# A change to a kernel

A Trainium2 kernel in Tile. Each change is traced through the code before it is run; then its result is given, and at the end why.

## The inputs

From the reference program:

~~~python
D_MODEL = 1024
BATCH = 1
SEQ = 1024
DEPTH = 1
DEC_BATCH = 8
DEC_SEQ = 8
PAST_LEN = 8192
PAGE_SIZE = 128
N_META = 16
RW_HEADS = 8
RW_HD = 64
D_RW = RW_HEADS * RW_HD
RW_W_LORA = 64
RW_A_LORA = 64
RW_G_LORA = 128
RW_SHIFT_W = 3 * D_RW + RW_W_LORA + RW_A_LORA + RW_G_LORA
RW_GN_EPS = 64e-5
ML_HEADS = 4
ML_HD = 128
D_ML = ML_HEADS * ML_HD
CONV_W = 4
ML_CHUNK = 64
ML_IN_W = 4 * D_ML + 2 * ML_HEADS
ML_GN_EPS = 1e-5
N_IN = RW_SHIFT_W + ML_IN_W + 2 * D_MODEL
D_FF = 4 * D_MODEL
RMS_EPS = 1e-6
kernel_name = "rwkv7_mlstm_gated_hybrid_step"
F32 = jnp.float32
_first_inputs = setup_inputs
_narrow_inputs = setup_inputs
~~~

## The kernel

This version passes the check below. Parts that the changes do not touch are left out, as marked.

~~~python
import math
from contextlib import ExitStack
import concourse.bass as bass
import concourse.tile as tile
from concourse import mybir
from concourse._compat import with_exitstack
F32 = mybir.dt.float32
F32R = mybir.dt.float32r
I32 = mybir.dt.int32
AF = mybir.ActivationFunctionType
ALU = mybir.AluOpType
AX = mybir.AxisListType
PSUM = bass.MemoryType.PSUM
# ... lines 14 to 21 left out
TU = TP + TS
# ... lines 23 to 26 left out
G = 3
# ... lines 28 to 40 left out
LATE = ("ident", "b_eps", "b_one")
P_MU, P_W0, P_A0, P_KK, P_KA, P_RK, P_GG, P_GB = 0, 14, 18, 22, 26, 30, 34, 38
P_CW, P_CB, P_MG, P_PRE1, P_POST1, P_PRE2, P_POST2, P_N = 42, 74, 82, 86, 94, 102, 110, 118
def _constants():
# ... lines 45 to 54 left out
    istk = (t[:, None] == col(64)[None, :]) * 1.0
    parts["istk"] = istk
    c = col(64)
    strict = (c[None, :] < t[:, None]) * 1.0
    same = (c[None, :] // 8 == t[:, None] // 8) * 1.0
# ... lines 60 to 62 left out
    parts["m2"] = incl
    parts["m2s"] = incl * same
# ... lines 65 to 79 left out
    off, at = {}, 0
    names = list(LATE) + [k for k in parts if k not in LATE]
    for k in names:
        off[k] = (at, parts[k].shape[1])
        at += parts[k].shape[1]
# ... lines 85 to 93 left out
def tile_hybrid_trunk_step(ctx, tc, x_prompt, x_sample, st_S, st_shift, st_C, st_n, st_m, st_conv,
# ... lines 95 to 99 left out
    _, _, OFF = _constants()
# ... lines 101 to 132 left out
    V = nc.vector
    PO = nc.gpsimd
    mm = nc.tensor.matmul
    NL = sum(OFF[k][1] for k in LATE)
    Cl = cp.tile([128, NL], F32, name="Cl")
    Ct = kp.tile([128, cst.shape[1] - NL], F32, name="Ct")
    K = {k: (Cl[:, a:a + n] if k in LATE else Ct[:, a - NL:a - NL + n]) for k, (a, n) in OFF.items()}
    ident, onesbd, ones = K["ident"], K["onesbd"], K["ones"]
# ... lines 141 to 153 left out
        V.tensor_scalar(out=y.bitcast(I32), in0=x.bitcast(I32), scalar1=-0.5, scalar2=1585603007.0, op0=ALU.mult, op1=ALU.add)
        c = 0.375 ** -2
        stt(t, y, -0.5 * c, y, ALU.mult, ALU.mult)
        V.tensor_tensor(out=t, in0=t, in1=x, op=ALU.mult)
        stt(y, t, 1.5, y, ALU.add, ALU.mult)
        stt(t, y, c, y, ALU.mult, ALU.mult)
        V.tensor_tensor(out=t, in0=t, in1=x, op=ALU.mult)
# ... lines 161 to 173 left out
    def wsplit(raw, wp, eng=None):
        hi = wp.tile(list(raw.shape), F32R, tag="hi", name="hi")
        nc.scalar.copy(out=hi, in_=raw)
# ... lines 177 to 181 left out
        for k in range(0, nk, step):
            PO.tensor_tensor(out=lo[:, k:k + step], in0=raw[:, k:k + step], in1=hi[:, k:k + step].bitcast(F32), op=ALU.subtract)
# ... lines 184 to 188 left out
    def gemm(ps, steps, n):
        last = len(steps) - 1
        for i, (wh, wl, xh, xl) in enumerate(steps):
# ... lines 192 to 211 left out
    def evac_to(R, lead, seg):
        end = lead + TP
        rs = R[:, end:end + 8 * seg].rearrange("p (q s) -> p q s", s=seg)
        def evac(i, a, n, ps):
            m = min(n, TP - a)
            nc.scalar.copy(out=R[:, lead + a:lead + a + m], in_=ps[:, :m])
            if m < n:
                nc.scalar.copy(out=rs[:, :, seg - 8:seg], in_=ps[:, m:n].rearrange("p (q t) -> p q t", t=8))
# ... lines 220 to 226 left out
        tiles = U_TILES
# ... lines 228 to 276 left out
    def shift_block(c0, b, zt):
        h = {}
        def begin():
            R = zr.tile([128, 1136], F32, tag="R", name="R", bufs=2)
# ... lines 281 to 319 left out
    with banks(s=4, m=2), ExitStack() as st:
        sp = st.enter_context(tc.tile_pool(name="st", bufs=1))
        xp = st.enter_context(tc.tile_pool(name="xp", bufs=3))
        one = sp.tile([1, 128], F32, name="one")
# ... lines 324 to 326 left out
        tiles, raws = [], []
# ... lines 328 to 347 left out
        for src, at, n_ in ((rw_mu, P_MU, 14), (rw_w0, P_W0, 4), (rw_a0, P_A0, 4), (rw_k_k, P_KK, 4),
# ... lines 349 to 354 left out
            dma(out=pr[at:at + n_], in_=src.rearrange("l (n p) -> (l n) p", p=128))
# ... lines 356 to 363 left out
        def norm(i):
# ... lines 365 to 368 left out
            act(out=ls[:n, i:i + 1], in_=ss[:n, i:i + 1], func=AF.Ln, scale=1.0 / D, bias=K["b_eps"][:n])
# ... lines 370 to 377 left out
        def turn_in(i, hf):
# ... lines 379 to 383 left out
            pv = ps.rearrange("p (k t) -> p k t", k=4)[:, :, :n]
# ... lines 385 to 387 left out
            for a_, e_ in cuts:
                nc.scalar.copy(out=U(0, kk, a_, e_ - a_), in_=pv[:, :, a_ - a:e_ - a])
            for a_, e_ in cuts:
                V.tensor_tensor(out=U(1, kk, a_, e_ - a_), in0=pv[:, :, a_ - a:e_ - a], in1=U(0, kk, a_, e_ - a_).bitcast(F32),
# ... lines 392 to 449 left out
    def wup_load(j):
        raw = lo_p.tile([128, 2, 128], F32, tag="wur", name="wur", bufs=1)
        for i, w in enumerate((rw_w_up, rw_a_up)):
# ... lines 453 to 455 left out
        nc.scalar.copy(out=wup[j][0], in_=raw)
        PO.tensor_tensor(out=wup[j][1], in0=raw, in1=wup[j][0].bitcast(F32), op=ALU.subtract)
    wup_load(0)
    dma(out=GUP, in_=rw_g_up[0])
    def spill(c0, dst, skip, gate=False):
        h = {}
        def begin():
            t_ = h["t"] = zr.tile([128, TU], F32, tag="R", name="gst", bufs=2)
            def ev(i, a, n, ps):
                if gate:
                    act(out=t_[:, a:a + n], in_=ps, func=AF.Tanh, scale=0.5)
                else:
                    nc.scalar.copy(out=t_[:, a:a + n], in_=ps)
            return ev
        return Block(c0, begin, lambda: dma(out=dst, in_=h["t"][:, skip:]), skip=skip)
    def ml_spill(n, h):
        skip = NMETA if n == 3 else 0
        mscr[n, h] = dp.tile([128, TU - skip], F32, name=f"mscr{n}{h}")
        return spill(1792 + 512 * n + 128 * h, mscr[n, h], skip)
    fill = [spill(3848 + 128 * b, gscr[b], NMETA, True) for b in range(16)]
    ml_blocks = [(n, h) for h in range(4) for n in (2, 3)] + [(n, h) for h in range(4) for n in (0, 1)]
    mscr = {}
    for n, h in ml_blocks[:NFILL - 16]:
        fill.append(ml_spill(n, h))
    for j in range(4):
        for g in range(6):
            if g == 0 and j:
                pair_block(j, 2)
                queue.append(None)
            for _ in range(FILLS[g] + (2 if j == 3 and g == 5 else 0)):
                if fill:
                    queue.append(fill.pop(0))
            if g == 5 and j < 3:
                pair_block(j + 1, 0)
                pair_block(j + 1, 1)
                queue.append(None)
    queue.extend(fill)
    rwk.enter_context(tc.manual_schedule(engines={mybir.EngineType.PE}))
    ZWA = Zs[0, "v"]
    for cs in (slice(0, 192), slice(192, TZ)):
        act(out=ZWA[0:64, cs], in_=ZWA[0:64, cs], func=AF.Tanh)
        for i, s, o in ((0, slice(0, 64), slice(64, 128)), (1, slice(64, 128), slice(0, 64))):
            nc.scalar.copy(out=Z2[s, i, cs], in_=ZWA[s, cs])
            V.tensor_tensor(out=Z2[o, i, cs], in0=ZWA[s, cs], in1=Z2[s, i, cs].bitcast(F32), op=ALU.subtract)
    act(out=SG, in_=SG, func=AF.Tanh, scale=0.5)
    V.tensor_scalar(out=SG, in0=SG, scalar1=0.5, scalar2=0.5, op0=ALU.mult, op1=ALU.add)
    gp = rwk.enter_context(tc.tile_pool(name="gp", bufs=1))
    bd = {n: gp.tile([128, G, 2, 64], F32, name="bd" + n) for n in ("a", "b", "x")}
    bd["k"] = [gp.tile([128, G, 2, 64], F32, name=f"bdk{i}") for i in range(2)]
    ATb = gp.tile([128, G, 2, 2, 64], F32, name="ATb")
    KB = gp.tile([128, G, 3, 64], F32, name="KB")
    LMS = [gp.tile([128, G, 65], F32, name=f"LM{i}") for i in range(3)]
    for t_ in LMS:
        PO.memset(t_[:, :, 0:1], 1.0)
    RBs = [gp.tile([128, G, 2, 64], F32, name=f"RB{i}") for i in range(2)]
    Vb = gp.tile([128, 2, 64], F32, name="Vb")
    bdL = gp.tile([128, 4, 2, 64], F32, name="bdL")
    Sq = gp.tile([128, 8, 128], F32, name="Sq")
    CVB = gp.tile([128, 130], F32, name="CVB")
    PO.memset(CVB, 0.0)
    for h in range(2):
        PO.tensor_scalar(out=CVB[64 * h:64 * h + 64, 65 * h:65 * h + 64], in0=K["istk"][64 * h:64 * h + 64],
                         scalar1=1.0, scalar2=-1.0 / 64, op0=ALU.mult, op1=ALU.add)
        PO.memset(CVB[64 * h:64 * h + 64, 65 * h + 64:65 * h + 65], 1.0 / 64)
    for t_ in [bdL, Vb, ATb] + [bd[n] for n in "abx"] + bd["k"]:
        PO.memset(t_, 0.0)
    V.tensor_copy(out=KB[:, :, 0, :], in_=K["istk"].unsqueeze(1).broadcast_to([128, G, 64]))
    for t_ in RBs:
        V.tensor_copy(out=t_[:, :, 1, :], in_=K["istk"].unsqueeze(1).broadcast_to([128, G, 64]))
    HP = [slice(0, 64), slice(64, 128)]
    HQ = [slice(0, 32), slice(64, 96)]
    QZ = gp.tile([128, 32 * G], F32, name="QZ")
    PO.memset(QZ, 0.0)
    obr = gp.tile([128, 128], F32R, name="obr")
    V.tensor_copy(out=obr, in_=onesbd)
    def g3(ap):
        return ap.rearrange("p (c t) -> p c t", c=G)
    NG = NSLOT // G
    ndr = [dp.tile([128, 16 * G], F32, name=f"ndr{i}") for i in range(4 * NG)]
    c3 = lambda ps_: ps_[:, :GC].rearrange("p (c x) -> p c x", c=G)
    b3 = lambda ap: ap.unsqueeze(1).broadcast_to([128, G, 64])
    def pcopy(out, in_):
        PO.tensor_scalar(out=out, in0=in_, scalar1=1.0, scalar2=0.0, op0=ALU.mult, op1=ALU.add)
    v3 = lambda ps_: ps_[:, :128 * G].rearrange("p (c x) -> p c x", c=G)
    flat = lambda t_: t_.rearrange("p h t -> p (h t)")
    def head_sum(ps, x, hi, lo, eng):
        hr, xr = hi.bitcast(F32R), lo.bitcast(F32R)
        nc.scalar.copy(out=hr, in_=x)
        eng.tensor_tensor(out=xr, in0=x, in1=hi, op=ALU.subtract)
        return lambda: [mm(ps(), lhsT=obr, rhs=t_, start=(y == 0), stop=(y == 1)) for y, t_ in enumerate((hr, xr))]
    def tl(n, sh=(GC,), bufs=1):
        return gp.tile([128] + list(sh), F32, tag=n, name=n, bufs=bufs)
    def hmm(o, l, r_, **kw):
        for s in HP:
            mm(o[s], lhsT=l[s], rhs=r_[s], **kw)
    def masked(out, in0, nm, w, smp):
# ... lines 552 to 560 stand in the diff
        smp = g == NG - 1
        st["smp"] = smp
        Z = [Zs[j, n] for n in "rkv"]
        cs = slice(GC * g, GC * g + GC)
        zr, zk, zv = Z[0][:, cs], Z[1][:, cs], Z[2][:, cs]
        js = slice(128 * j, 128 * j + 128)
        pc = lambda p0: PRM[:, p0 + j:p0 + j + 1]
        par = g % 2
        bk, RB = bd["k"][par], RBs[par]
        st["bk"], st["RB"] = bk, RB
        sq = tl("sq")
        act(out=sq, in_=zk, func=AF.Square, scale=pc(P_KK))
        pk = bank("a")
        mm(pk[:, 0:2], lhsT=sq[:, 0:128], rhs=onesbd[:, 0:128:64], start=True, stop=True)
        mm(pk[:, 2:4], lhsT=sq[:, 64:192], rhs=onesbd[:, 0:128:64], start=True, stop=True)
        rho = tl("rho", (4,))
        for h, s in enumerate(HP):
            V.tensor_scalar(out=rho[s, 1:3], in0=pk[64:, h:4:2], scalar1=1e-24, scalar2=None, op0=ALU.max)
            V.tensor_scalar(out=rho[s, 0:1], in0=pk[:64, h:h + 1], scalar1=1e-24, scalar2=None, op0=ALU.max)
        V.reciprocal(out=rho[:, :G], in_=rho[:, :G])
        ps = bank("a")
        for i in range(2):
            for x in range(2):
                mm(ps[:, GC * i:GC * i + GC], lhsT=wup[j][x][:, i], rhs=Z2[:, i, cs], start=(x == 0), stop=(x == 1))
        wa = tl("wa", (2, GC))
        act(out=wa[:, 0], in_=ps[:, 0:GC], func=AF.Tanh, scale=0.5, bias=PRH[:, P_W0 + j:P_W0 + j + 1])
        act(out=wa[:, 1], in_=ps[:, GC:2 * GC], func=AF.Tanh, scale=0.5, bias=PRH[:, P_A0 + j:P_A0 + j + 1])
        q0 = 4 * (g - 4)
        if q0 >= 0:
            for h, s in enumerate(HP):
                dma(out=bdL[s, :, h, :], in_=st_S[0, q0:q0 + 4, 2 * j + h].rearrange("q v k -> v q k"))
        yield
        V.tensor_scalar(out=wa, in0=wa, scalar1=0.5, scalar2=0.5, op0=ALU.mult, op1=ALU.add)
        tw, ta = wa[:, 0], wa[:, 1]
        cc = tl("cc")
        V.tensor_tensor_scan(out=cc, data0=K["rms" if smp else "rm"], data1=tw, initial=0.0, op0=ALU.mult, op1=ALU.add)
        li = tl("li")
        lt = LMS[(j * NG + g) % 3]
        st["lam"] = lam = lt[:, :, 1:65]
        if smp:
            PO.tensor_tensor(out=tw, in0=cc, in1=tw, op=ALU.subtract)
            lx = g3(tl("lx"))
            act(out=lx, in_=g3(tw), func=AF.Exp, scale=-DECAY)
        else:
            lx = lt[:, :, 0:64]
        act(out=lam, in_=g3(cc), func=AF.Exp, scale=-DECAY)
        act(out=li, in_=cc, func=AF.Exp, scale=DECAY)
        bt = tl("bt")
        V.scalar_tensor_tensor(out=bt, in0=zk, scalar=pc(P_KK), in1=ta, op0=ALU.mult, op1=ALU.mult)
        at = tw
        V.scalar_tensor_tensor(out=g3(at), in0=g3(zk), scalar=NKK[:, j:j + 1], in1=lx, op0=ALU.mult, op1=ALU.mult)
        for h, s in enumerate(HP):
            nc.scalar.copy(out=bd["a"][s, :, h, :], in_=g3(at)[s])
        V.tensor_tensor(out=KB[:, :, 2, :], in0=g3(bt), in1=g3(li), op=ALU.mult)
        act(out=ta, in_=ta, func=AF.Identity, scale=pc(P_KA), bias=OKA[:, j:j + 1])
        V.tensor_tensor(out=ta, in0=ta, in1=zk, op=ALU.mult)
        V.tensor_tensor(out=KB[:, :, 1, :], in0=g3(ta), in1=g3(li), op=ALU.mult)
        PO.tensor_tensor(out=RB[:, :, 0, :], in0=g3(zr), in1=lam, op=ALU.mult)
        for h, s in enumerate(HP):
            nc.scalar.copy(out=bd["b"][s, :, h, :], in_=KB[s, :, 2, :])
        for h, s in enumerate(HP):
            nc.scalar.copy(out=bk[s, :, 1 - h, :], in_=KB[s, :, 1, :])
        yield
        X1 = tl("X1", (G, 192), bufs=2)
        for c0, n in ((0, 2), (2, 1)):
            ps = bank("a")
            for c in range(c0, c0 + n):
                mm(ps[:, 192 * (c - c0):192 * (c - c0) + 192], lhsT=flat(bd["a"][:, c]), rhs=flat(KB[:, c]), start=True, stop=True)
            for c in range(c0, c0 + n):
                V.scalar_tensor_tensor(out=X1[:, c], in0=ps[:, 192 * (c - c0):192 * (c - c0) + 192], scalar=rho[:, c:c + 1],
                                       in1=K["m1s" if smp and c == 2 else "m1"], op0=ALU.mult, op1=ALU.mult)
        st["X1"] = X1
        nd4 = tl("bt", (G, 4, 16))
        V.tensor_tensor(out=nd4.rearrange("p c b s -> p c (b s)"), in0=X1[:, :, 128:192], in1=b3(K["m16"]), op=ALU.mult)
        nd = tl("nd", (G, 16))
        V.tensor_reduce(out=nd, in_=nd4.rearrange("p c b s -> p c s b"), axis=AX.X, op=ALU.add)
        scr = ndr[j * NG + g]
        dma(out=scr, in_=nd.rearrange("p c s -> p (c s)"))
        NR = tl("NR", (16, G, 16))
        dma(out=NR.rearrange("p t c s -> p (t c s)"),
            in_=scr.rearrange("(b t) x -> b (t x)", b=8).unsqueeze(1).broadcast_to([8, 16, 256 * G]))
        st["NR"] = NR
        yield
        ps = bank("a")
# ... lines 645 to 657 stand in the diff
        ps = bank("a")
        for c in range(G):
            mm(ps[:, 128 * c:128 * c + 128], lhsT=flat(bd["b"][:, c]), rhs=flat(RB[:, c]), start=True, stop=True)
        V.scalar_tensor_tensor(out=ta, in0=zr, scalar=pc(P_RK), in1=ta, op0=ALU.mult, op1=ALU.mult)
        MB = tl("MB", (G, 128), bufs=2)
        masked(MB, v3(ps), "m2", 64, smp)
        nc.scalar.copy(out=MB[:, :, 64:128], in_=v3(ps)[:, :, 64:128])
        st["MB"] = MB
        yield
        ps = bank("a")
        mm(ps[:, 0:GC], lhsT=onesbd, rhs=ta, start=True, stop=True)
        mm(ps[:, GC:2 * GC], lhsT=GUP[:, js], rhs=SG[:, cs], start=True, stop=True)
        bv, gg = tl("bv", bufs=3), tl("gg", bufs=3)
        V.tensor_tensor(out=bv, in0=ps[:, 0:GC], in1=zv, op=ALU.mult)
        nc.scalar.copy(out=gg, in_=ps[:, GC:2 * GC])
        st["bv"], st["gg"] = bv, gg
        if q0 >= 0:
            ps = bank("a")
            for q in range(4):
                nc.tensor.transpose(ps[:, 128 * q:128 * q + 128], bdL[:, q].rearrange("p h k -> p (h k)"), ident)
            nc.scalar.copy(out=Sq[:, q0:q0 + 4].rearrange("p q x -> p (q x)"), in_=ps)
        yield
    def stage_b(j, g, st):
        X1, NR = st["X1"], st["NR"]
        x = tl("x", (G, 16))
        tmp = tl("tmp", (G, 16))
        V.tensor_copy(out=x, in_=K["xi"].unsqueeze(1).broadcast_to([128, G, 16]))
        for s in range(15):
            n = 15 - s
            V.tensor_tensor(out=tmp[:, :, :n], in0=NR[:, s + 1:16, :, s].rearrange("p t c -> p c t"),
                            in1=x[:, :, s:s + 1].broadcast_to([128, G, n]), op=ALU.mult)
            V.tensor_tensor(out=x[:, :, s + 1:16], in0=x[:, :, s + 1:16], in1=tmp[:, :, :n], op=ALU.add)
        XC, QC, XT = tl("XC", (G, 64)), tl("QC", (G * 32,)), tl("XT", (G, 64))
        V.tensor_tensor(out=XC.rearrange("p c (b t) -> p c b t", b=4), in0=x.unsqueeze(2).broadcast_to([128, G, 4, 16]),
                        in1=K["m16"].rearrange("p (b t) -> p b t", b=4).unsqueeze(1).broadcast_to([128, G, 4, 16]), op=ALU.mult)
        odd = lambda ap: ap.rearrange("p (b d) -> p b d", d=32)[:, :, 16:]
        V.transpose(out=XT, in_=XC)
        yield
        ps = bank("b")
        for c in range(G):
            for s in HP:
                mm(ps[s, 32 * c:32 * c + 32], lhsT=X1[s, c, 128:192], rhs=odd(XC[s, c]), start=True, stop=True)
        p4 = lambda t_: t_.rearrange("p (c b d) -> p c b d", c=G, d=16)
        V.tensor_tensor(out=p4(QC), in0=p4(ps[:, :32 * G]), in1=odd(K["mw32"]).unsqueeze(1).broadcast_to([128, G, 2, 16]), op=ALU.mult)
        yield
        ps = bank("b")
        for c in range(G):
            hmm(ps[:, 32 * c:32 * c + 32], XT[:, c], QC[:, 32 * c:32 * c + 32], start=True, stop=True)
        xv = XC.rearrange("p c (b d) -> p c b d", d=32)[:, :, :, 16:]
        V.tensor_tensor(out=xv, in0=p4(ps[:, :32 * G]), in1=xv, op=ALU.add)
        V.transpose(out=XT, in_=XC)
        for h, s in enumerate(HP):
            nc.scalar.copy(out=bd["x"][s, :, h, :], in_=XC[s])
        yield
        ps = bank("b")
        for c in range(G):
            for s, q in zip(HP, HQ):
                mm(ps[q, 32 * c:32 * c + 32], lhsT=X1[s, c, 128:160], rhs=XC[s, c, 32:], start=True, stop=True)
        for i, q in enumerate(HQ):
            V.tensor_copy(out=QZ[q], in_=ps[q, :32 * G])
        yield
        ps = bank("b")
        for c in range(G):
            for s, q in zip(HP, HQ):
                mm(ps[q, 32 * c:32 * c + 32], lhsT=XT[s, c, :32], rhs=QZ[s, 32 * c:32 * c + 32], start=True, stop=True)
        for h, q in enumerate(HQ):
            V.tensor_copy(out=bd["x"][q, :, h, 32:], in_=ps[q, :32 * G].rearrange("p (c d) -> p c d", c=G))
        yield
        ps = bank("b")
        for c in range(G):
            mm(ps[:, 128 * c:128 * c + 128], lhsT=flat(bd["x"][:, c]), rhs=X1[:, c, 0:128], start=True, stop=True)
        pv = ps[:, :128 * G].rearrange("p (c a t) -> p c a t", c=G, a=2)
        at = ATb.rearrange("p c a h t -> p c (a h) t")
        nc.scalar.copy(out=at[HP[0], :, 0::3], in_=pv[HP[0]])
        V.tensor_copy(out=at[HP[1], :, 1:3], in_=pv[HP[1]])
        yield
    def stage_c(j, g, st, SS_):
        smp, RB, MB, Vs, lam, bk = (st[k] for k in ("smp", "RB", "MB", "Vs", "lam", "bk"))
        m = G - smp
        pc = lambda p0: PRM[:, p0 + j:p0 + j + 1]
        f1, f2 = sbank(), sbank()
        for c in range(G):
            mm(f1[:, 128 * c:128 * c + 128], lhsT=flat(ATb[:, c, 0]), rhs=MB[:, c], start=True, stop=True)
        for c in range(G):
            o = f2[:, 128 * c:128 * c + 128]
            mm(o, lhsT=flat(bk[:, c]), rhs=flat(RB[:, c]), start=True, stop=False)
            mm(o, lhsT=flat(ATb[:, c, 1]), rhs=MB[:, c], start=False, stop=True)
        f1v = f1[:, :128 * G].rearrange("p (c a t) -> p c a t", c=G, a=2)
        f2v = f2[:, :128 * G].rearrange("p (c a t) -> p c a t", c=G, a=2)
        GH, MR = tl("GH", (G, 2, 64)), tl("MR", (G, 2, 64))
        bm = lambda n, s: K[n][s, :64].unsqueeze(1).broadcast_to([64, m, 64])
        for h, s in enumerate(HP):
            o = HP[1 - h]
            V.tensor_tensor(out=GH[s, :m, h], in0=f1v[s, :m, 1], in1=bm("istk", s), op=ALU.add)
            nc.scalar.copy(out=GH[o, :m, h], in_=f2v[o, :m, 1])
        for h, s in enumerate(HP):
            o = HP[1 - h]
            V.tensor_tensor(out=MR[s, :m, h], in0=f1v[s, :m, 0], in1=RB[s, :m, 0, :], op=ALU.add)
            V.tensor_tensor(out=MR[o, :m, h], in0=f2v[o, :m, 0], in1=bm("m2", o), op=ALU.mult)
        if smp:
            hq, rq_, mq = tl("hq", (64,)), tl("rq", (64,)), tl("mq", (64,))
            nc.scalar.copy(out=hq, in_=f2v[:, 2, 1])
# ... lines 760 to 772 stand in the diff
            sm_ = {}
            def smp_head(hf):
                qs = slice(4 * hf, 4 * hf + 4)
                tq = K["tq"][:, qs].unsqueeze(2).broadcast_to([128, 4, 64])
                r4 = lambda ap: ap.unsqueeze(1).broadcast_to([128, 4, 64])
                B8, dgl, H8, Gc = q4("smpB"), q4("smpD"), q4("smpH"), q4("smpG")
                V.tensor_tensor(out=B8, in0=r4(MB[:, 2, 64:128]), in1=tq, op=ALU.mult)
                PO.tensor_tensor(out=dgl, in0=r4(K["istk"]), in1=le[:, qs, 7:8].broadcast_to([128, 4, 64]), op=ALU.mult)
                PO.tensor_tensor(out=H8, in0=r4(hq), in1=tq, op=ALU.mult)
                ps = sbank()
                f4 = lambda ap: ap.rearrange("p q k -> p (q k)")
                mm(ps[:, 0:256], lhsT=flat(ATb[:, 2, 0]), rhs=f4(B8), start=True, stop=True)
                mm(ps[:, 256:512], lhsT=onesbd, rhs=f4(dgl), start=True, stop=True)
                V.tensor_tensor(out=Gc, in0=ps[:, 0:256].rearrange("p (q k) -> p q k", q=4), in1=r4(K["istk"]), op=ALU.add)
                lamb = q4("smpB")
                nc.scalar.copy(out=f4(lamb), in_=ps[:, 256:512])
                sm_["t"] = (H8, Gc, lamb)
            def smp_tail(hf):
                H8, Gc, lamb = sm_["t"]
                ps = cbank()[:, :256]
                f4 = lambda ap: ap.rearrange("p q k -> p (q k)")
                mm(ps, lhsT=flat(Vb), rhs=f4(H8), start=True, stop=False)
                for q in range(4):
                    mm(ps[:, 64 * q:64 * q + 64], lhsT=Sq[:, 4 * hf + q], rhs=Gc[:, q], start=False, stop=(q == 3))
                So = q4("smpD")
                V.tensor_tensor(out=f4(So), in0=ps, in1=f4(lamb), op=ALU.mult)
                dma(out=o_sS[0, 4 * hf:4 * hf + 4, 2 * j:2 * j + 2].rearrange("q h v k -> (h v) q k"), in_=So)
        yield
        py = sbank()
        late = []
        for c in range(G):
            sl = G * g + c
# ... lines 805 to 823 stand in the diff
        if smp:
            yo = py[:, 128:192]
            mm(yo, lhsT=flat(Vb), rhs=mq, start=True, stop=False)
            for q in range(8):
                mm(yo[:, 8 * q:8 * q + 8], lhsT=Sq[:, q], rhs=rq_[:, 8 * q:8 * q + 8], start=False, stop=(q == 7))
            smp_head(0)
            yield
        y0 = 64 if g == 0 else 0
        ny = GC - y0
        ys = st["ys"] = tl("ys", bufs=2)
        nc.scalar.copy(out=ys[:, :ny], in_=py[:, y0:GC])
        if smp:
            smp_tail(0)
            yield
            smp_head(1)
            yield
            smp_tail(1)
            ps = cbank()
            Sf = tl("Sf", (64,))
            V.tensor_scalar(out=Sf, in0=S[:, :64], scalar1=S[:, 64:65], scalar2=None, op0=ALU.add)
            nc.tensor.transpose(ps[:64, :128], Sf, ident)
            So = tl("dg", (G, 64))
            V.tensor_copy(out=So[:64, :2].rearrange("p h k -> p (h k)"), in_=ps[:64, :128])
            dma(out=o_pS[0, 0, 2 * j:2 * j + 2].rearrange("h v k -> v h k"), in_=So[:64, :2])
        yield
    def stage_d(j, g, st):
        ys, bv, gg = st["ys"], st["bv"], st["gg"]
        pc = lambda p0: PRM[:, p0 + j:p0 + j + 1]
        y0 = 64 if g == 0 else 0
        ny = GC - y0
        if st["smp"]:
            pc_ = sbank()
            mm(pc_[:, :64], lhsT=K["cent"], rhs=ys[:, 128:192], start=True, stop=True)
            nc.scalar.copy(out=ys[:, 128:192], in_=pc_[:, :64])
        c0 = y0 // 64
        sq = tl("sqd", (G, 64))
        act(out=sq[:, c0:].rearrange("p c t -> p (c t)"), in_=ys[:, :ny], func=AF.Square)
        sv = sq[:, c0:].rearrange("p c t -> p (c t)")
        sr = head_sum(lambda: pv_[:, :ny], sv, tl("nt")[:, :ny], tl("yo")[:, :ny], PO)
        yield
        sv = sq[:, c0:].rearrange("p c t -> p (c t)")
        pv_ = cbank()
        sr()
        V.tensor_scalar(out=sv, in0=pv_[:, :ny], scalar1=1.0 / 64, scalar2=RW_EPS, op0=ALU.mult, op1=ALU.add)
        yield
        dg, nt = tl("dg"), tl("nt")
        newton(dg[:, :ny], sv, nt[:, :ny])
        yield
        yo = tl("yo")
        V.scalar_tensor_tensor(out=yo[:, :ny], in0=ys[:, :ny], scalar=pc(P_GG), in1=dg[:, :ny], op0=ALU.mult, op1=ALU.mult)
        V.scalar_tensor_tensor(out=yo[:, :ny], in0=yo[:, :ny], scalar=pc(P_GB), in1=bv[:, y0:GC], op0=ALU.add, op1=ALU.add)
        V.tensor_tensor(out=yo[:, :ny], in0=yo[:, :ny], in1=gg[:, y0:GC], op=ALU.mult)
        dma(out=yscr[j][:, GC * g + y0 - 64:GC * g + GC - 64], in_=yo[:, :ny])
        yield
    ORDER = (('c', 7), ('a', 0), ('c', 7), ('b', 3), ('c', 6), ('a', 6), ('c', 0), ('c', 9), ('d', 1), ('a', 0), ('b', 8), ('b', 4), ('b', 3), ('d', 0), ('a', 0), ('b', 6), ('e', 4), ('d', 0), ('e', 10), ('a', 0), ('b', 8), ('a', 0))
    ORDER_B = (('c', 6), ('a', 0), ('p', 68), ('b', 0), ('c', 15), ('c', 6), ('d', 0), ('a', 11), ('c', 0), ('c', 2), ('b', 0), ('a', 0), ('b', 7), ('b', 1), ('b', 4), ('d', 0), ('a', 0), ('e', 4), ('a', 0), ('b', 15), ('a', 1), ('e', 10), ('d', 0))
    ORDER_A = (('a', 39), ('a', 3), ('a', 6), ('a', 0), ('a', 7), ('a', 13))
    def run_step(gens, order, units, smp=False):
        todo = [(x, w) for x, w in order if x in gens or x == "p" or (x == "e" and smp)]
        tot = sum(w for _, w in todo)
        did = acc_ = 0
        for x, w in todo:
            next(gens.get("c" if x == "e" else x, iter(())), None)
            acc_ += w
            want = units * acc_ // tot
            pull(want - did)
            did = want
        for x in "dcba":
            for _ in gens.get(x, ()):
                pull(2)
    steps = [(j, g) for j in range(4) for g in range(NG)]
    NS = len(steps)
    sts = {st_: {} for st_ in steps}
    SS_ = {}
    blocks(2)
    mix_all()
    blocks(1)
    mix_all()
    for i in range(NS + 3):
        gens = {}
        for x, f, d in (("d", stage_d, 3), ("c", stage_c, 2), ("b", stage_b, 1)):
            if 0 <= i - d < NS:
                k = steps[i - d]
                gens[x] = f(*k, sts[k], SS_) if x == "c" else f(*k, sts[k])
# ... lines 908 to 947 left out
    rp = mls.enter_context(tc.tile_pool(name="rp", bufs=1))
# ... lines 949 to 953 left out
    PO.memset(SCE, 1.0)
# ... lines 955 to 957 left out
    rq = rt.enter_context(tc.tile_pool(name="rq", bufs=1))
    RST = rq.tile([4, TU], F32, name="RST")
    dma(out=RST, in_=rows_in[:, :TU])
    ib = rq.tile([4, 2], F32, name="ib")
    dma(out=ib[:, 0:1], in_=ml_i_bias.rearrange("l h -> h l"))
    dma(out=ib[:, 1:2], in_=ml_f_bias.rearrange("l h -> h l"))
    m0 = rq.tile([4, 8], F32, name="m0")
    dma(out=m0, in_=st_m[0].rearrange("q h -> h q"))
    IG = rq.tile([4, TU], F32, name="IG")
    FG = rq.tile([4, TU], F32, name="FG")
    LF = rq.tile([4, TU], F32, name="LF")
    MT = rq.tile([4, TU], F32, name="MT")
    GR = rq.tile([4, TU], F32, name="GR")
    E2 = rq.tile([68, TU], F32, name="E2")
    smp8 = lambda t_: t_[:, TP:TU].rearrange("p (q t) -> p q t", t=8)
    tiles = [{} for _ in range(4)]
# ... lines 974 to 981 left out
    def conv_block(n, h):
        b = 4 * n + h
        st = {}
        cw = lambda t_: PRH[:, P_CW + 8 * t_ + b:P_CW + 8 * t_ + b + 1]
        def begin():
            R = st["R"] = zr.tile([128, 1136], F32, tag="R", name="R", bufs=2)
            st["acc"] = rp.tile([128, TU], F32, tag="acc", name="acc")
            st["out"] = None if (n, h) in CSP else mtile(h, n)
            copy, rs = evac_to(R, 3, 11)
            st["rs"] = rs
            V.memset(R[:, 0:3], 0.0)
            V.tensor_copy(out=rs[:, :, 0:3], in_=CVT[:, b].rearrange("p (q c) -> p q c", c=3))
            def evac(i, a, n_, ps):
                copy(i, a, n_, ps)
                conv(a, n_, ps)
            return evac
        def conv(a, n_, src):
            R, rs, acc, out = st["R"], st["rs"], st["acc"], st["out"]
# ... lines 1000 to 1013 left out
        def done():
            V.tensor_copy(out=CO[:, b, 0:3], in_=st["R"][:, TP:TP + 3])
            V.tensor_copy(out=CO[:, b, 3:27].rearrange("p (q c) -> p q c", c=3), in_=st["rs"][:, :, 8:11])
            if (n, h) in CSP:
                t_, acc = st["R"][:, :TU], st["acc"]
# ... lines 1019 to 1024 left out
    def vo_load(h):
# ... lines 1026 to 1029 left out
        PO.tensor_scalar(out=oT, in0=oT, scalar1=1.0, scalar2=None, op0=ALU.add)
    sk = PRH[:, P_CW:P_CW + 32].rearrange("p (t b) -> p t b", b=8)[:, :, 4:8]
    V.tensor_scalar(out=sk, in0=sk, scalar1=128.0 ** -0.5, scalar2=None, op0=ALU.mult)
    sk = PRH[:, P_CB + 4:P_CB + 8]
    V.tensor_scalar(out=sk, in0=sk, scalar1=128.0 ** -0.5, scalar2=None, op0=ALU.mult)
    queue.extend([conv_block(0, 0), conv_block(1, 0), conv_block(0, 3)])
    wr = wp.tile([128, 8, 36], F32, tag="raw", name="wr", bufs=1)
    PO.memset(wr, 0.0)
# ... lines 1038 to 1040 left out
    nc.scalar.copy(out=wh[:, :, 0:36], in_=wr)
    PO.tensor_tensor(out=wh[:, :, 64:100], in0=wr, in1=wh[:, :, 0:36].bitcast(F32), op=ALU.subtract)
    nc.scalar.copy(out=wh[:, :, 36:64], in_=wr[:, :, 4:32])
    blocks(1)
    for a, n in U_TILES:
        ps = gbank()
# ... lines 1047 to 1056 left out
    act(out=LF, in_=LF, func=AF.Ln, bias=K["b_one"][:4])
    V.scalar_tensor_tensor(out=LF, in0=FG, scalar=0.0, in1=LF, op0=ALU.min, op1=ALU.subtract)
    BT = FG
    V.tensor_tensor_scan(out=BT, data0=RST, data1=LF, initial=0.0, op0=ALU.mult, op1=ALU.add)
    V.tensor_tensor(out=GR, in0=IG, in1=BT, op=ALU.subtract)
    tm = rq.tile([4, 8], F32, name="tm")
    V.tensor_tensor(out=tm, in0=smp8(LF)[:, :, 0], in1=m0, op=ALU.add)
    V.tensor_tensor(out=smp8(IG)[:, :, 0], in0=smp8(IG)[:, :, 0], in1=tm, op=ALU.max)
    V.memset(smp8(LF)[:, :, 0], NEG)
    V.tensor_tensor_scan(out=MT, data0=LF, data1=IG, initial=0.0, op0=ALU.add, op1=ALU.max)
    AR = IG
    V.tensor_tensor(out=AR, in0=BT, in1=MT, op=ALU.subtract)
    dma(out=adr, in_=AR)
    PO.memset(E2, 0.0)
    V.tensor_copy(out=E2[0:4, 0:16], in_=AR[:, 0:16])
    V.tensor_tensor(out=E2[0:4, 16:TP].rearrange("p (c t) -> p c t", t=128), in0=AR[:, 16:TP].rearrange("p (c t) -> p c t", t=128),
                    in1=MT[:, 15:15 + SEQ].rearrange("p (c t) -> p c t", t=128)[:, :, 0:1].broadcast_to([4, 8, 128]), op=ALU.add)
    V.tensor_tensor(out=smp8(E2[0:4]), in0=smp8(AR), in1=m0.unsqueeze(2).broadcast_to([4, 8, 8]), op=ALU.add)
    act(out=E2[0:4], in_=E2[0:4], func=AF.Exp)
    act(out=E2[32:36], in_=MT, func=AF.Exp, scale=-1.0)
    nc.scalar.copy(out=E2[64:68], in_=GR)
    for c0 in (0, 5):
        ps = sbank()
# ... lines 1080 to 1085 left out
    ps = sbank()
# ... lines 1087 to 1090 left out
    V.tensor_copy(out=DEC, in_=ps[:, :64].rearrange("p (h c) -> p h c", h=4))
# ... lines 1092 to 1095 left out
    def mlstm_head(h, tail):
        qF, kF, vF, oT = [mtile(h, n) for n in range(4)]
        tl = lambda n, sh, bufs=1: mp.tile([128] + list(sh), F32, tag=n, name=n, bufs=bufs)
        Kt, Vx = tl("Kt", (9, 128)), tl("Vx", (9, 130))
        K9, V9 = tl("K9", (128,), 2), tl("V9", (130,), 2)
        PO.memset(Vx[:, :, 128:129], 1.0)
        PO.memset(V9[:, 128:129], 1.0)
        GA = tl("GA", (TU,))
        dma(out=GA, in_=adr[h:h + 1].broadcast_to([128, TU]))
        def tok(src, dst, d9):
            for c0 in (1, 5):
# ... lines 1107 to 1110 left out
                nc.scalar.copy(out=dst[:, c0:c0 + 4, :128], in_=ps.rearrange("p (c x) -> p c x", c=4))
                yield
            ps = sbank()
            for i, (c, d) in enumerate(((0, dst[:, 0]), (9, d9))):
                a, n = CH[c]
                nc.tensor.transpose(ps[:n, 128 * i:128 * i + 128], src[:, a:a + n], ident)
            for i, (c, d) in enumerate(((0, dst[:, 0]), (9, d9))):
# ... lines 1118 to 1138 left out
        def finish(Hn, m, cidx):
# ... lines 1140 to 1142 left out
            at = lambda d, i: d[:, i:i + 1]
# ... lines 1144 to 1147 left out
            for i, x in enumerate(hv):
                act(out=x, in_=x, func=AF.Identity, scale=at(d1, i), accum_out=at(d0, i))
            V.tensor_scalar(out=d0, in0=d0, scalar1=-1.0 / 128, scalar2=None, op0=ALU.mult)
            hs = tl("hs", (128,))
            for i, x in enumerate(hv):
                act(out=hs, in_=x, func=AF.Square, bias=at(d0, i), accum_out=at(d1, i))
# ... lines 1154 to 1156 left out
            for i, x in enumerate(hv):
                act(out=x, in_=x, func=AF.Identity, scale=at(d2, i), bias=at(d0, i))
# ... lines 1159 to 1169 left out
        def states(c0, m, A, Cx):
            n = CH[c0][1]
            kw = tl("kw", (4, 128))
            V.tensor_tensor(out=kw[:n, :m], in0=Kt[:n, c0:c0 + m], in1=A[:n, :m, n - 1:n].broadcast_to([n, m, 128]), op=ALU.mult)
# ... lines 1174 to 1200 left out
        A0, _ = scores(0, 1, K["mmin"])
        A, Pm = scores(1, 4, K["mmin"])
# ... lines 1203 to 1210 left out
        A, Pm2 = scores(5, 4, K["mmin"])
        yield
        C0 = tl("C0", (8, 130))
        for q0 in (0, 4):
# ... lines 1215 to 1217 left out
            nc.scalar.copy(out=C0[:, q0:q0 + 4, :128], in_=ps.rearrange("p (q x) -> p q x", q=4))
            yield
        nT = NTT.rearrange("p (q h) -> p q h", h=4)[:, :, h]
        V.tensor_copy(out=C0[:, :, 128], in_=nT)
        Hns = {1: tl("Hn", (4, 130)), 5: tl("Hm", (5, 130))}
        PO.memset(Hns[5][64:, 4], 0.0)
# ... lines 1224 to 1228 left out
        A9, P9 = scores(9, 1, K["mmins"])
        qw = tl("qw", (576,))
        PO.memset(qw, 0.0)
        V.tensor_copy(out=qw.rearrange("p (q s) -> p q s", s=72)[:, :, 0:8], in_=smp8(qF))
# ... lines 1233 to 1236 left out
        ps = sbank()
# ... lines 1238 to 1242 left out
        V.tensor_tensor(out=Hns[5][:64, 4, :129], in0=ps[:64, 130:259], in1=ti[:64, :129], op=ALU.add)
        f2 = finish(Hns[5], 5, 5)
        next(f2)
        def rest():
# ... lines 1247 to 1254 left out
            PO.tensor_tensor(out=KM[:64], in0=K9[:64].unsqueeze(1).broadcast_to([64, 8, 128]), in1=wl8.unsqueeze(2).broadcast_to([64, 8, 128]), op=ALU.mult)
            dq = DEC[:, h, 8:16]
            PO.tensor_tensor(out=L, in0=L, in1=dq.unsqueeze(2).broadcast_to([128, 8, 128]), op=ALU.mult)
# ... lines 1258 to 1282 left out
    def y_split(src, dh, dl, n, eng=V):
        nc.scalar.copy(out=dh, in_=src)
# ... lines 1285 to 1295 left out
    def y_load(r0, r1):
        for i in range(r0, r1):
            yt = rp.tile([128, TU], F32, tag="acc", name="yt")[:, :TO]
            dma(out=yt, in_=yscr[i])
            y_split(yt, Y(0, i), Y(1, i), TO, PO if i % 2 else V)
# ... lines 1301 to 1330 left out
    def run_head(h, plan, hooks={}):
        prev = tails.pop() if tails else iter(())
        for i, _ in enumerate(mlstm_head(h, tails)):
# ... lines 1334 to 1338 left out
    def y_start():
# ... lines 1340 to 1342 left out
        for i in range(4):
            y_split(stg[i], Y(0, i), Y(1, i), TO, PO if i in YPO else V)
# ... lines 1345 to 1380 left out
    ps = sbank()
# ... lines 1382 to 1384 left out
    V.tensor_copy(out=no[:, :128], in_=ps[:32, :128])
    V.tensor_copy(out=no[:4, 128:], in_=ps[:4, 128:256])
# ... lines 1387 to 1407 left out
    for m in range(8):
# ... lines 1409 to 1415 left out
        for a, n in O_TILES:
# ... lines 1417 to 1419 left out
            (V if m > 5 else PO).tensor_tensor(out=gb[:, a:a + n], in0=ga[:, a:a + n], in1=gb[:, a:a + n], op=ALU.add)
# ... lines 1421 to 1435 left out
    dma(out=gam1, in_=post1.broadcast_to([128, D]))
    dma(out=gam2, in_=pre2.broadcast_to([128, D]))
# ... lines 1438 to 1446 left out
        V.tensor_scalar(out=v_, in0=v_, scalar1=1.0 / D, scalar2=1e-6, op0=ALU.mult, op1=ALU.add)
# ... lines 1448 to 1452 left out
        V.scalar_tensor_tensor(out=un[:n], in0=ACC[:n, i], scalar=r2[:n], in1=gam2[:n], op0=ALU.mult, op1=ALU.mult)
        un_[i] = un
    def pre_turn(i, un_):
        n, un = BL[i][1], un_.pop(i)
        for h in range(2):
# ... lines 1458 to 1461 left out
            pv = pt.rearrange("p (k t) -> p k t", k=4)[:, :, :n]
            ks = slice(4 * h, 4 * h + 4)
            uh, ul = [mgb[:, y, ks, i, :128] if i < 8 else mgb[:, y, ks, :, 128:] for y in range(2)]
            if i == 8:
                pv = pv.rearrange("p k (b c) -> p k b c", c=8)
            nc.scalar.copy(out=uh, in_=pv)
            V.tensor_tensor(out=ul, in0=pv, in1=uh.bitcast(F32), op=ALU.subtract)
# ... lines 1469 to 1471 left out
    late = ctx.enter_context(ExitStack())
    late.enter_context(tc.manual_schedule(engines={mybir.EngineType.PE}))
# ... lines 1474 to 1494 left out
    def post(i, n, ps, r):
        V.scalar_tensor_tensor(out=ACC[:n, i, 512:], in0=ps, scalar=r, in1=gam1[:n, 512:], op0=ALU.mult, op1=ALU.mult)
        V.scalar_tensor_tensor(out=ACC[:n, i, :512], in0=ACC[:n, i, :512], scalar=r, in1=gam1[:n, :512], op0=ALU.mult, op1=ALU.mult)
        PO.tensor_tensor(out=ACC[:n, i], in0=ACC[:n, i], in1=xts[i][:n], op=ALU.add)
# ... lines 1499 to 1502 left out
    for hf in range(2):
# ... lines 1504 to 1509 left out
        for p, (i, n) in enumerate(seq):
            if hf == 0 and p == 4:
                for t_, k in zip(mgt, (slice(0, 3), slice(3, 8, 2), slice(4, 7, 2))):
                    for y in range(2):
                        nc.scalar.copy(out=t_[:, :, 64 * y:64 * y + 64].rearrange("p k (b c) -> p k b c", c=8),
# ... lines 1515 to 1548 left out
            if p == 8:
                r = rstd(SS[:, 7:9, 0])
                for k, ps in enumerate((ps6, ps)):
# ... lines 1552 to 1573 left out
    for tile_ in O_TILES[:2]:
        for f, w in enumerate(wu):
# ... lines 1576 to 1581 left out
    for f, w in enumerate(wu):
# ... lines 1583 to 1595 left out
    stile = lambda: upp.tile([128, 4, 128], F32, tag="S", name="S", bufs=3)
    htile = lambda: upp.tile([128, 4, HQ2], F32, tag="H", name="H")
    def t_quads(q):
# ... lines 1599 to 1610 left out
        def fin_(n, x):
            nc.scalar.copy(out=Tv(n, 0), in_=x)
# ... lines 1613 to 1622 left out
    def operand(src):
# ... lines 1624 to 1626 left out
        nc.scalar.copy(out=t_[:, 0], in_=src)
        PO.tensor_tensor(out=t_[:, 1], in0=src, in1=t_[:, 0].bitcast(F32), op=ALU.subtract)
# ... lines 1629 to 1641 left out
        S = [stile() for _ in range(4)]
        ops = {1: operand(A[0][0]), 2: operand(A[0][1])}
        V.tensor_tensor(out=S[0], in0=A[1][0], in1=A[1][1], op=ALU.add)
        V.tensor_tensor(out=S[1], in0=S[0], in1=A[0][0], op=ALU.subtract)
        ops[6] = operand(S[1])
        ops[5] = operand(S[0])
        V.tensor_tensor(out=S[2], in0=A[0][0], in1=A[1][0], op=ALU.subtract)
        ops[7] = operand(S[2])
        V.tensor_tensor(out=S[3], in0=A[0][1], in1=S[1], op=ALU.subtract)
# ... lines 1651 to 1665 left out
    def pair(p, ops):
        X, H = {}, {}
        add = lambda o, ps, x: V.tensor_tensor(out=o, in0=ps, in1=x, op=ALU.add)
        for n in PORDER:
            for q in range(2):
                ps = gbank()[:, :HQ2]
                prod(n, ops[n], ps, q)
                if n == 1:
                    X[q] = upp.tile([128, HQ2], F32, tag="X", name="X", bufs=4)
                    H[q] = htile()
                    nc.scalar.copy(out=X[q], in_=ps)
# ... lines 1677 to 1710 left out
    late.close()
# ... lines 1712 to 1719 left out
    def h_load(f):
# ... lines 1721 to 1723 left out
        nc.scalar.copy(out=hi, in_=hr)
        V.tensor_tensor(out=lo, in0=hr, in1=hi.bitcast(F32), op=ALU.subtract)
        for y, src in enumerate((hi, lo)):
            for q in range(2):
                v = src[:, 544 * q:544 * q + 544]
                v = v.rearrange("p (u s c) -> p u s c", u=2, s=2) if f < NCONV else v.rearrange("p (s u c) -> p u s c", u=2, s=2)
                nc.scalar.copy(out=st_[:, 64 * y + 32 * q:64 * y + 32 * q + 32].rearrange("p (u s c) -> p u s c", u=2, s=2),
# ... lines 1731 to 1734 left out
        ps = gbank()[:n, :w]
# ... lines 1736 to 1738 left out
    def down_tail(fs, wd, cs):
        ps, hf = gbank(), cs.start // 512
        steps = [(f, w_[y]) for f, w_ in zip(fs, wd) for y in range(2)]
        for k, (f, w_) in enumerate(steps):
# ... lines 1743 to 1745 left out
    for g, fs in enumerate(groups):
        for f in fs:
            h_load(f)
        if g == 0:
            dma(out=gam3, in_=post2.broadcast_to([128, D]))
# ... lines 1751 to 1757 left out
        for i, n in BL:
            for cs in HALF:
                ps = down(fs, wd, i, n, cs) if i < 8 else down_tail(fs, wd, cs)
                if g == 0:
                    nc.scalar.copy(out=ACC[:, i, cs], in_=ps)
# ... lines 1763 to 1770 left out
    PO.tensor_tensor(out=ACC[:64, 8], in0=ACC[:64, 8], in1=lower, op=ALU.add)
    def add_part(i, n, cs, k):
        ps = down(fs, wd, i, n, cs) if i < 8 else down_tail(fs, wd, cs)
        V.tensor_tensor(out=ACC[:n, i, cs], in0=ps[:n], in1=ACC[:n, i, cs], op=ALU.add)
# ... lines 1775 to 1778 left out
        PO.tensor_tensor(out=ACC[:n, i, cs], in0=ACC[:n, i, cs], in1=gam3[:n, cs], op=ALU.mult)
    def final(i, n, cs, r):
        V.scalar_tensor_tensor(out=ACC[:n, i, cs], in0=ACC[:n, i, cs], scalar=r, in1=HT[:n, i, cs], op0=ALU.mult, op1=ALU.add)
# ... lines 1782 to 1784 left out
        V.scalar_tensor_tensor(out=nw[:, 2, :m], in0=SQ[:, p:p + m, 0], scalar=1e-6, in1=SQ[:, p:p + m, 1], op0=ALU.add, op1=ALU.add)
# ... lines 1786 to 1789 left out
    for p, (i, n) in enumerate(ends):
        for k, (a, b) in enumerate(((0, 512), (512, 1024)) if p < 8 else ((0, 512), (512, 832), (832, 1024))):
# ... lines 1792 to 1801 left out
    V.tensor_tensor(out=nw[:, 2, 1:2], in0=nw[:, 2, 1:2], in1=SQ[:, 9, 0:1], op=ALU.add)
# ... lines 1803 to 1805 left out
    PO.tensor_tensor(out=ACC[:, 6, 512:], in0=ACC[:, 6, 512:], in1=HT[:, 6, 512:], op=ALU.add)
# ... lines 1807 to 1819 left out
def kernel(**inputs):
# ... lines 1821 to 1835 left out
    for i, (shape, dtype) in enumerate(_OUTS):
# ... lines 1837 to 1843 left out
~~~

## The check

Each version is built for the chip and then run in the instruction-level simulator with its race detector on. The run must end, and the outputs must be finite and agree with the reference within bounds. A version can fail by a data race, a semaphore race, a deadlock, NaN or inf, wrong values, a read of memory that it has not written, or a refusal by the build. The simulator fills memory that was never written with NaN and refuses most reads of bytes that still belong to an earlier tile. Tile gives a tile its slot at its first write; tiles of one tag take their slots in the order in which the code first writes them, while other ready work may be reordered; a deadlock over slots is found when the kernel is built.

## Change 1, to the kernel above

~~~diff
--- before.py
+++ after.py
@@ -552,9 +552,6 @@
         for c0, n, m in ([(0, 2, nm), (2, 1, nm + "s")] if smp else [(0, G, nm)]):
             V.tensor_tensor(out=out[:, c0:c0 + n, :w], in0=in0[:, c0:c0 + n, :w],
                             in1=K[m][:, :w].unsqueeze(1).broadcast_to([128, n, w]), op=ALU.mult)
-    vst = {}
-    def vs_tile(j, g):
-        vst[j, g] = tl("Vs", (G, 2, 65), bufs=2)
     def stage_a(j, g, st):
         if g == 3 and j < 3:
             wup_load(j + 1)
@@ -645,13 +642,11 @@
         vw = 64 if smp else 65
         mm(ps[:, 0:130], lhsT=zv[:, 0:128], rhs=CVB, start=True, stop=True)
         mm(ps[:, 130:130 + 2 * vw], lhsT=zv[:, 64:192], rhs=ident if smp else CVB, start=True, stop=True)
-        if (j, g) not in vst:
-            vs_tile(j, g)
-        Vs = st["Vs"] = vst[j, g]
+        Vs = st["Vs"] = tl("Vs", (G, 65), bufs=3)
         for h, s in ((0, HP[1]), (1, HP[0])):
             ev = ps[64:, :260].rearrange("p (c v) -> p c v", v=65)[:, h:4:2] if not smp else ps[64:, 65 * h:65 * h + 65].unsqueeze(1)
-            nc.scalar.copy(out=Vs[s, 1:3 - smp, h], in_=ev)
-            nc.scalar.copy(out=Vs[s, 0, h], in_=ps[:64, 65 * h:65 * h + 65])
+            nc.scalar.copy(out=Vs[s, 1:3 - smp], in_=ev)
+            nc.scalar.copy(out=Vs[s, 0], in_=ps[:64, 65 * h:65 * h + 65])
             if smp:
                 nc.scalar.copy(out=Vb[s, h, :], in_=ps[64:, 130 + 64 * h:194 + 64 * h])
         yield
@@ -760,13 +755,16 @@
             V.tensor_tensor(out=rq_, in0=f1v[:, 2, 0], in1=RB[:, 2, 0, :], op=ALU.add)
             V.tensor_tensor(out=mq, in0=f2v[:, 2, 0], in1=K["m2s"][:, :64], op=ALU.mult)
         if g == 0:
+            SS_[j] = tl("St", (65,), bufs=3)
+            PO.memset(SS_[j], 0.0)
+        def both(out, vl, vr, sl, sr):
             for h, s in enumerate(HP):
-                PO.memset(Vs[s, 0, h], 0.0)
-        if not smp and (j, g + 1) not in vst:
-            vs_tile(j, g + 1)
-        def ymm(c, yo):
+                mm(out[s], lhsT=vl(h)[HP[1 - h]], rhs=vr(h)[HP[1 - h]], start=True, stop=False)
             for h, s in enumerate(HP):
-                mm(yo[s], lhsT=Vs[:, c, h, :64], rhs=MR[:, c, h], start=True, stop=True)
+                mm(out[s], lhsT=sl(h)[s], rhs=sr(h)[s], start=False, stop=True)
+        def ymm(c, yo, S0):
+            mr = lambda h: MR[:, c, h]
+            both(yo, lambda h: Vs[:, c, :64], mr, lambda h: S0[:, :64], mr)
         if smp:
             q4 = lambda n, i=None: tl(n, (4, 64))
             le = lam[:, 2].rearrange("p (q t) -> p q t", t=8)
@@ -805,19 +803,18 @@
             yo = py[:, 64 * c:64 * c + 64]
             if sl < NSLOT - 1:
                 pS = cbank()[:, :65]
-                for h, s in enumerate(HP):
-                    mm(pS[s], lhsT=GH[:, c, h], rhs=Vs[:, c, h], start=True, stop=True)
+                S0, gh = SS_[j], lambda h: GH[:, c, h]
+                both(pS, gh, lambda h: Vs[:, c], gh, lambda h: S0)
                 lc = lam[:, c, 63:64]
                 if smp and c == 1:
                     S = gp.tile([128, 65], F32, tag="S", name="S")
                     V.tensor_scalar(out=S, in0=pS, scalar1=lc, scalar2=None, op0=ALU.mult)
                 else:
-                    Vn, cn = (Vs, c + 1) if c < G - 1 else (vst[j, g + 1], 0)
-                    for h, s in enumerate(HP):
-                        V.tensor_scalar(out=Vn[s, cn, h], in0=pS[s], scalar1=lc[s], scalar2=None, op0=ALU.mult)
+                    SS_[j] = tl("St", (65,), bufs=3)
+                    V.tensor_scalar(out=SS_[j], in0=pS, scalar1=lc, scalar2=None, op0=ALU.mult)
                 for f in late:
                     f()
-                late = [lambda c=c, yo=yo: ymm(c, yo)] if sl else []
+                late = [lambda c=c, yo=yo, S0=S0: ymm(c, yo, S0)] if sl else []
                 yield
         for f in late:
             f()
~~~

### Trace

**1. The hunks.**
- Hunk 1 removes `vst` and `vs_tile`.
- Hunk 2 makes `Vs` a `[128, 3, 65]` tile, tag "Vs", `bufs=3`, allocated in `stage_a`. The ScalarE copies lose the `h` index.
- Hunk 3 adds the state tile "St", `[128, 65]`, `bufs=3`, zeroed by GpSimd at `g == 0`. It adds `both`, four matmuls with K=64. `ymm` now calls it on slices of `py`, an `sbank()`.
- Hunk 4 computes `pS`, a `cbank()`, through `both`. The new state goes into a fresh "St" tile by one VectorE op. The late lambda binds `S0`.

**2. Layout of `Vs`.** The loop is `for h, s in ((0, HP[1]), (1, HP[0]))`. Head 0's values land on partitions 64:128 and head 1's on 0:64, so head h sits at `HP[1 - h]`. Before, the state of head h filled `Vs[HP[h], c, h]` and the values filled the other half, giving one K=128 operand.

Now `both` reads `vl(h)[HP[1 - h]]` for values and `sl(h)[s]` for state. `GH[o, :m, h]` comes from `f2v` and is the values half. `GH[s, :m, h]` comes from `f1v` plus `istk` and is the state half. The two K=64 products sum to the old K=128 product for `pS`, and likewise for `ymm` with `MR`. The arithmetic agrees.

**3. Who writes each byte read.** For non-sample groups, `Vs[s, 1:3]` and `Vs[s, 0]` are written on both halves, shapes `[64, 2, 65]` and `[64, 65]`. For the sample group, `Vs[s, 1:2]` and `Vs[s, 0]` are written, and c=2 is not.

With `smp = g == NG - 1` and `NG = NSLOT // G`, c=2 gives `sl = 3g + 2`. `NSLOT` is left out, but `run` loops over `range(6)` groups and `m = G - smp` treat c=2 of the last group as the sample slot, which `if sl < NSLOT - 1` skips in the passing code as well; `GH[:, :2]` and `Vs[:, :2]` are the parts written and read.

`S0` at `g == 0`, c=0 is the `PO.memset(SS_[j], 0.0)` tile. Later ones are written whole by `V.tensor_scalar(out=SS_[j], in0=pS, ...)`, and `pS` is covered on both halves by `out[s]`. No unwritten read arises.

**4. Slots of "St".**
- g=0: A (memset). c=0 reads A and writes B, with no late call since `sl` = 0.
- c=1 reads B, writes C, and defers `ymm(1, B)`.
- c=2 reads C and writes D into A's slot, whose only reader is c=0's `pS`. Then `ymm(1, B)` runs.
- After the loop `ymm(2, C)` runs.
- g=1, c=0 reads D and writes E into B's slot, whose readers are already traced.
- A middle trip writes the new tile while the current state and the previous one (pending `ymm`) are live: three tiles, three slots.
- Last group: c=0 writes one "St", and c=1 writes tag "S". The next j's memset takes the slot of a tile two steps old.

One question remains: the write at trip c needs the slot of the state from trip c−2, read by `ymm(c-2)`. That was issued in trip c−1's `for f in late`, ahead of trip c's `pS` on the PE queue. No cycle forms.

**5. Slots of "Vs".** `stage_c` runs two steps behind `stage_a` (`("c", stage_c, 2)`). At step i, tiles i, i−1 and i−2 are live, and tile i−3 finished its readers at step i−1. `bufs=3` suffices. Space per partition: "Vs" goes from 2 × 1560 B to 3 × 780 B, and "St" adds 3 × 260 B, equal in total before padding.

**6. Accumulation flags in `both`.** Issue order for `pS`:
- m1: out 0:64, operands 64:128, start.
- m2: out 64:128, operands 0:64, start.
- m3: out 0:64, operands 0:64, accumulate.
- m4: out 64:128, operands 64:128, accumulate.

The Trainium skill, "PSUM — Partial Sum Buffer", states that a first matmul clears the written-bits over the bank only on the quadrants it writes. So m2 clears quadrants 2-3 and leaves m1's bits on quadrants 0-1. m3 and m4 add correctly.

For `py`, each `ymm` finishes its four matmuls before the next `start=True` on that bank. The clear drops bits, not data. In the sample group the `Vb` matmul follows the last `f()` and opens its own columns 128:192. The sums hold if the writes are ordered.

**7. Are they ordered?** The Trainium skill, "TensorE: Matmul & The Clock Gate", says the row of the tile position comes from where the operands start in SBUF and the column from where the output starts in PSUM. It also says matmuls in distinct row groups run concurrently, starting about 4 ns apart. The positions (row, column) are:
- m1 (64, 0)
- m2 (0, 64)
- m3 (0, 0)
- m4 (64, 64)

m1 and m3 are different row tiles of the same 64×64 mode. They write the same bank, partitions 0:64, the same 65 columns. m2 and m4 do the same on partitions 64:128.

The Trainium skill, "PSUM — Partial Sum Buffer", warns that different row tiles cannot access one bank at the same time and that software must synchronise them. It reports the collision error measured for one bank × quadrant at 4 or more fp32 columns; here there are 65.

What separates m1 from m3? Only m2, which occupies yet another tile. Tile gives two TensorE instructions queue order alone, and that order is not enough across row tiles into one bank. Program-order start and end still allow overlap.

Could a data wait separate them? m3 needs `S0`, which may hold it back on some trips. `GH` is already needed by m1. In `ymm`, `S0` was consumed by `pS` one trip earlier, so m3 and m4 issue with no new wait for it. A wait on the `S0` writer orders m3 after GpSimd or VectorE, not after m1's completion. The pair is unordered: a PSUM bank conflict.

**8. Contrast with the removed lines and `hmm`.** The old `mm(pS[s], lhsT=GH[:, c, h], ...)` used all 128 rows, so only column tiles shared the bank. In `hmm`, row 0 writes quadrants 0-1 and row 64 writes quadrants 2-3, which are disjoint quadrants. `both` puts two row tiles on the same quadrants and columns.

**9. Remaining operands.** `lhsT` and `rhs` start on the same partition in each of the four matmuls, at 0 or 64. The outputs are fp32 within one bank. GpSimd touches only SBUF. The new `tensor_scalar` has one PSUM input and a `[128, 1]` scalar `lc`, all starting at partition 0. "St" has one writer per tile.

**10. Weighing.** Values, slots, space and coverage close in steps 2 to 6 and 9. The open fault is step 7: accumulation across two PE row tiles into one bank × quadrant with nothing but queue order between them. It is first met at `pS` for j=0, g=0, c=0 (m1 against m3), and without any incidental wait on `S0` in `ymm(1, ...)`. It is structural, repeated on every trip. The forecast is a reported PSUM bank conflict; a build refusal of the same pattern, or a pass if in-order PE writes are taken as safe, are the lesser possibilities.

Verdict before the run: it fails with a data race (chance of passing: 27 in 100).

### Result

The version failed with a data race.

~~~text
PsumBankConflict: PSUM bank conflict (core 0): PE WRITE(c_1607) and the earlier PE WRITE(c_1607) both use PSUM bank 7, partitions 0-31, and nothing orders them: the earlier instruction is PE instruction #732 and engine PE is only synchronized with PE instructions through #718. PSUM collision: two Tensor Engine matmuls from different row tiles (stationary operands at SBUF partitions 64 and 0, tiling mode 64x64) write the same PSUM bank quadrant (partitions 0-63 and 0-63) without ordering. The PE array runs different row tiles of one tiling mode concurrently; on trn2 this is NRT error 1004 (PSUM_COLLISION) at 4 or more fp32 columns per matmul and silently wrong sums at 1-2 columns.
Prior Instruction I-1608 :  PE Matmult wait:S[Activation_49]>=139 out=[dt.float32@c_1607_set:[[512, 64], [1, 65]]] in=[dt.float32@Vs_1246_set+12480:[[195, 64], [1, 65]], dt.float32@GH_1552_set+24576:[[384, 64], [1, 64]]] start_tensor_calc=True stop_tensor_calc=False tile_size=(64, 64) tile_position=(64, 0)  update:S[PE_49]++1
Current Instruction I-1610 :  PE Matmult wait:S[DVE_49]>=184 out=[dt.float32@c_1607_set:[[512, 64], [1, 65]]] in=[dt.float32@St_1562_set:[[65, 64], [1, 65]], dt.float32@GH_1552_set:[[384, 64], [1, 64]]] start_tensor_calc=False stop_tensor_calc=True tile_size=(64, 64) tile_position=(0, 0)  update:S[PE_49]++1
~~~

## Trying a fix

Step 7 found this: I-1608 is its m1 (tile position 64, 0) and I-1610 its m3 (0, 0), both writing `pS`, c_1607 in bank 7. The repair must give both products of a head one row tile, in `pS` and likewise in `ymm`.

~~~diff
--- before.py
+++ after.py
@@ -646,6 +646,6 @@
         for h, s in ((0, HP[1]), (1, HP[0])):
             ev = ps[64:, :260].rearrange("p (c v) -> p c v", v=65)[:, h:4:2] if not smp else ps[64:, 65 * h:65 * h + 65].unsqueeze(1)
-            nc.scalar.copy(out=Vs[s, 1:3 - smp], in_=ev)
-            nc.scalar.copy(out=Vs[s, 0], in_=ps[:64, 65 * h:65 * h + 65])
+            nc.scalar.copy(out=Vs[HP[h], 1:3 - smp], in_=ev)
+            nc.scalar.copy(out=Vs[HP[h], 0], in_=ps[:64, 65 * h:65 * h + 65])
             if smp:
                 nc.scalar.copy(out=Vb[s, h, :], in_=ps[64:, 130 + 64 * h:194 + 64 * h])
@@ -744,10 +744,10 @@
         for h, s in enumerate(HP):
             o = HP[1 - h]
-            V.tensor_tensor(out=GH[s, :m, h], in0=f1v[s, :m, 1], in1=bm("istk", s), op=ALU.add)
-            nc.scalar.copy(out=GH[o, :m, h], in_=f2v[o, :m, 1])
+            V.tensor_tensor(out=GH[s, :m, 0], in0=f1v[s, :m, 1], in1=bm("istk", s), op=ALU.add)
+            nc.scalar.copy(out=GH[s, :m, 1], in_=f2v[o, :m, 1])
         for h, s in enumerate(HP):
             o = HP[1 - h]
-            V.tensor_tensor(out=MR[s, :m, h], in0=f1v[s, :m, 0], in1=RB[s, :m, 0, :], op=ALU.add)
-            V.tensor_tensor(out=MR[o, :m, h], in0=f2v[o, :m, 0], in1=bm("m2", o), op=ALU.mult)
+            V.tensor_tensor(out=MR[s, :m, 0], in0=f1v[s, :m, 0], in1=RB[s, :m, 0, :], op=ALU.add)
+            V.tensor_tensor(out=MR[s, :m, 1], in0=f2v[o, :m, 0], in1=bm("m2", o), op=ALU.mult)
         if smp:
             hq, rq_, mq = tl("hq", (64,)), tl("rq", (64,)), tl("mq", (64,))
@@ -759,11 +759,10 @@
             PO.memset(SS_[j], 0.0)
         def both(out, vl, vr, sl, sr):
-            for h, s in enumerate(HP):
-                mm(out[s], lhsT=vl(h)[HP[1 - h]], rhs=vr(h)[HP[1 - h]], start=True, stop=False)
-            for h, s in enumerate(HP):
-                mm(out[s], lhsT=sl(h)[s], rhs=sr(h)[s], start=False, stop=True)
+            for s in HP:
+                mm(out[s], lhsT=vl[s], rhs=vr[s], start=True, stop=False)
+            for s in HP:
+                mm(out[s], lhsT=sl[s], rhs=sr[s], start=False, stop=True)
         def ymm(c, yo, S0):
-            mr = lambda h: MR[:, c, h]
-            both(yo, lambda h: Vs[:, c, :64], mr, lambda h: S0[:, :64], mr)
+            both(yo, Vs[:, c, :64], MR[:, c, 1], S0[:, :64], MR[:, c, 0])
         if smp:
             q4 = lambda n, i=None: tl(n, (4, 64))
@@ -804,6 +803,6 @@
             if sl < NSLOT - 1:
                 pS = cbank()[:, :65]
-                S0, gh = SS_[j], lambda h: GH[:, c, h]
-                both(pS, gh, lambda h: Vs[:, c], gh, lambda h: S0)
+                S0 = SS_[j]
+                both(pS, GH[:, c, 1], Vs[:, c], GH[:, c, 0], S0)
                 lc = lam[:, c, 63:64]
                 if smp and c == 1:
~~~

Head h now keeps values and state on `HP[h]`. Its two matmuls share position (0, 0) or (64, 64), so queue order suffices and the row tiles use disjoint quadrants, as in `hmm`. Tile shapes and slot counts stay. `Vb`, `hq` and `mq` keep their crossed layout together. The partition-shifting writes resemble the `Z2` writes that pass. The remaining risk is a fault the early stop hid, such as slots or a sample-group write. Chance of passing: 87 in 100.

The patched version passed the check.

The pass confirms that one row tile per head and output half removes the conflict; the patched version was not run on a chip. The patch cures the fault: four K=64 matmuls, the "St" tile and the smaller `Vs` stay, and no ordering is added. It gives up the crossed layout of `Vs`, `GH` and `MR`. One row tile per head is one repair, not the only one as "must" says: the conflict would also be gone if the later product waited for the earlier one to complete, or if the two went to different banks and were added afterwards. `ymm` is mended through `both` as well, though no run tested that hunk alone.

## Why change 1 failed

The rule comes from the Trainium skill, "PSUM — Partial Sum Buffer": different row tiles may not use one bank at once, and software must order them. The measurement on that page and the check both take it per bank × quadrant. Before the change `mm(pS[s], lhsT=GH[:, c, h], rhs=Vs[:, c, h], ...)` spanned all 128 rows, so no second row tile existed.

The two halves of the output still share a bank, which the page's broader vendor wording forbids; the simulator pass does not settle that for the chip. At 65 columns a chip would likely raise error 1004 on the version before the patch (not run).

The trace in hindsight. Step 7 decided it.

Step 10 said "first met at `pS` for j=0, g=0, c=0", and the message agrees on the trip: the offsets 12480 = 64 × 195 in `Vs` and 24576 = 64 × 384 in `GH` are partition 64 at c=0 and h=0, and the name `St_1562`, numbered just after `GH_1552`, points to the tile allocated at `g == 0`. The message does not print j.

Step 7 was wrong to dismiss `GH` because it is "already needed by m1". In the failing version m1 reads the half of `GH` that `nc.scalar.copy` writes and m3 the half that `V.tensor_tensor` writes, which fits a wait on `Activation_49` in the one and on `DVE_49` in the other. That wait does not order m3 after m1, so the conclusion of step 7 stands.

Step 3 rested on the left-out `NSLOT` and cited `range(6)`, which in the printed lines belongs to the fill loop. The banks in steps 6 and 7 rest on the unprinted `cbank()` and `sbank()`.

The first result settles that the build accepts the pattern and that the race detector does not accept queue order across row tiles of one tiling mode that write the same bank quadrant. The `ymm` conflict was not reported; the patched version removes that pattern too.

To carry over. When a K=128 matmul is split into K=64 matmuls that accumulate into one PSUM output, list each one's operand start partition and output partitions. Two of one tiling mode from different row tiles that write the same bank quadrant can collide, and PE queue order does not prevent it; a wait for the earlier one to complete or an explicit drain must come between them. This holds for any two such matmuls of one tiling mode, whether or not they accumulate and whichever columns they write.
